# A change to a kernel

A Trainium2 kernel in raw Bass. Each change is traced through the code before it is run; then its result is given, and at the end why.

## The inputs

From the reference program:

~~~python
D_MODEL = 2048
BATCH = 1
SEQ = 256
DEPTH = 2
DEC_BATCH = 8
DEC_SEQ = 1
PAST_LEN = 2048
PAGE_SIZE = 128
N_A_LAYERS = DEPTH // 2
N_B_LAYERS = DEPTH - N_A_LAYERS
RMS_EPS = 1e-6
D_POOL = D_MODEL
POOL_WINDOWS = (2, 4, 8, 16)
N_POOL_GROUPS = len(POOL_WINDOWS)
POOL_GROUP_DIM = D_POOL // N_POOL_GROUPS
POOL_STATE = max(POOL_WINDOWS) - 1
HEAD_DIM = 128
DIL_PATTERNS = ((128, 1), (512, 4), (2048, 16))
N_DIL_GROUPS = len(DIL_PATTERNS)
HEADS_PER_GROUP = D_MODEL // 256
N_KV_HEADS = HEADS_PER_GROUP // 2
KV_DIM = N_KV_HEADS * HEAD_DIM
DIL_BLOCK = 128
MAX_WINDOW = max(w for w, _ in DIL_PATTERNS)
N_MEM = 256
MEM_HEADS = 4
MEM_HEAD_DIM = 128
MEM_DIM = MEM_HEADS * MEM_HEAD_DIM
D_FF = -(-8 * D_MODEL // (3 * 256)) * 256
kernel_name = 'yoco_pool_dilated_mem_decoder_step'
~~~

The reference program's inputs, by name, type and shape:

~~~text
x_prompt: float32 [1, 256, 2048]
x_sample: float32 [8, 1, 2048]
mem_prompt: float32 [1, 256, 2048]
state_pool: float32 [1, 8, 15, 2048]
cache_win_k: float32 [8, 2048, 4, 128]
cache_win_v: float32 [8, 2048, 4, 128]
cache_mem_k: float32 [2, 8, 256, 4, 128]
cache_mem_v: float32 [2, 8, 256, 4, 128]
norm_mix: float32 [2, 2048]
norm_mem_q: float32 [2, 2048]
norm_mem_kv: float32 [2, 2048]
norm_ffn: float32 [2, 2048]
pool_w_in: float32 [1, 2048, 2048]
pool_w_group: float32 [1, 4, 512, 512]
pool_scale: float32 [1, 2048]
pool_w_out: float32 [1, 2048, 2048]
norm_kv: float32 [2048]
w_k_shared: float32 [2048, 512]
w_v_shared: float32 [2048, 512]
dil_w_q: float32 [1, 2048, 3072]
dil_w_o: float32 [1, 1024, 2048]
mem_w_q: float32 [2, 2048, 512]
mem_w_k: float32 [2, 2048, 512]
mem_w_v: float32 [2, 2048, 512]
mem_w_o: float32 [2, 512, 2048]
ffn_w_gate: float32 [2, 2048, 5632]
ffn_w_up: float32 [2, 2048, 5632]
ffn_w_down: float32 [2, 5632, 2048]
norm_final: float32 [2048]
~~~

## The kernel

This version passes the check below. Parts that the changes do not touch are left out, as marked.

~~~python
from contextlib import ExitStack
import numpy as np
import concourse.bass as bass
from concourse import mybir
F32 = mybir.dt.float32
F32R = mybir.dt.float32r
ALU = mybir.AluOpType
ACT = mybir.ActivationFunctionType
AX = mybir.AxisListType
P = 128
D = 2048
DC = D // P
TP = 256
TS = 8
T = TP + TS
# ... lines 16 to 20 left out
NG = 3
# ... lines 22 to 25 left out
NST = 15
# ... lines 27 to 29 left out
BLK = 2048
NSPLIT = 4
PARTS = (16, 16, 12)
GAIN = {"memkv": (0, 16), "mix": (32, 48), "memq": (64, 80), "ffn": (96, 112), "kv": (128,), "final": (144,),
# ... lines 34 to 46 left out
N0, G0 = {}, {}
# ... lines 48 to 59 left out
for _l in range(2):
    CACHED += [((f"mk{_l}", i), s) for i, s in enumerate((9, 10, 5, 9))]
    CACHED += [((f"mv{_l}", i), s) for i, s in enumerate((0, 1, 2, 3))]
# ... lines 63 to 72 left out
KT0 = {"m0": 0, "m1": TS}
STORED = [64, 64, 128, 128, 192, 192]
GAINS_IN = 16 * 7
XHI = {"memkv0": 0, "mix0": 1}
XS0 = {"memq0": 0, "ffn0": 16, "kv": 32, "mix1": 48, "memq1": 64, "ffn1": 80}
# ... lines 78 to 84 stand in the diff
    with ctx:
        def sb(name, shape, dt=F32):
            return ctx.enter_context(nc.sbuf_tensor(name, shape, dt))
        def sem(name):
            return ctx.enter_context(nc.semaphore(name))
# ... lines 90 to 94 left out
        raw = sb("raw", [P, NSPLIT, BLK])
        kx = sb("kx", [P, 2 * BLK])
        x = sb("x", [P, DC, T])
        with nc.sbuf_tensor("xs", [P, DC, 2, T], F32R) as xs:
            pass
        xs_flat = sb("xs_flat", [P, DC * 2 * T])
        with nc.sbuf_tensor("hA", [P, 8, 2, T], F32R) as hA:
# ... lines 102 to 105 left out
        att = sb("att", [P, 16 * T])
# ... lines 107 to 112 left out
        ident = sb("ident", [P, P])
        ones = sb("ones", [P, P])
        gains = sb("gains", [P, 176])
        R = sb("R", [P, T])
        Rc = sb("Rc", [P, 3])
        ssq = sb("ssq", [P, 2, T])
        eps = sb("eps", [P, 1])
        small = sb("small", [P, 32])
        ssqc = sb("ssqc", [P, 6])
        memT = kx[:, :].rearrange("p (m t) -> p m t", m=DC)
        tmp = sb("tmp", [P, 2360])
        qd = att[:, 0:12 * T].rearrange("p (a g h t) -> p a g h t", a=2, g=NG, h=2)
        qm = att[:, 0:4 * T].rearrange("p (h t) -> p h t", h=NH_MEM)
        NJ = P + 1
        def sample_keys():
            return kx[:, 0:TS * NG * NJ].rearrange("p (g b j) -> p g b j", g=NG, b=TS)
        def sample_values_at(kv, g, b):
            if kv == KVH - 1:
                home, at = xs_flat, 1152 + g * 1024
            elif g == 0:
                home, at = (kx, TS * NG * NJ) if b < TS - 1 else (tmp, 2064 - (TS - 1) * P)
            else:
                home, at = ((mKT[:, 0].rearrange("p h t -> p (h t)"), mV[:, 0].rearrange("p c k -> p (c k)"))[g - 1], 0)
            return home, at + b * P
        rows_in, rows_turned = kx[:, 0:NG * MEMD], kx[:, NG * MEMD:2 * NG * MEMD]
        k_turned = nc.dram_tensor("k_turned", (NG * MEMD, TS * P), F32, kind="Internal").ap()
        def KTm(b):
            home, at = ((kx, 0), (att, 4 * T), (kx, BLK), (hA_flat, 8 * T))[b // 2]
            return home[:, at + (b % 2) * 1024:at + (b % 2 + 1) * 1024].rearrange("p (h j) -> p h j", h=NH_MEM)
        QzD = att[:, 3168:3552].rearrange("p (k g b c) -> p k g b c", k=KVH, g=NG, b=TS)
        QzM = att[:, 3936:4064].rearrange("p (b h c) -> p b h c", b=TS, h=NH_MEM)
# ... lines 144 to 147 left out
        U, Ta, Tb = (tmp[:, i * 2 * UP:(i + 1) * 2 * UP].rearrange("p (m t) -> p m t", m=2) for i in range(3))
        wsum = tmp[:, 6 * UP:6 * UP + 128].rearrange("p (m b) -> p m b", m=DC)
        ut = kv_flat[:, 1024:1536].rearrange("p (m t) -> p m t", m=DC)
        ut_rows = kv_flat[:, 1536:2048]
        usm = tmp[:, 2200:2216].rearrange("p (m b) -> p m b", m=2)
        us2 = tmp[:, 2216:2232].rearrange("p (m b) -> p m b", m=2)
        invc = tmp[:, 2232:2296].rearrange("p (g t) -> p g t", g=4)
        stage = att[:, 0:1024]
        stage2 = att[:, 1024:2048]
        stage_u = kv_flat[:, 0:1024]
        zF = xs_flat[:, 0:16 * T].rearrange("p (j m t) -> p j m t", j=8, m=2)
        gain_rows = att[:, 2048:2304]
        VT = att[:, 2048:2048 + 4 * T].rearrange("p (h t) -> p h t", h=KVH)
        S = tmp[:, 0:1152]
# ... lines 162 to 167 left out
        PsDf = att[:, 3552:3552 + NG * NJ]
        PsD = PsDf.rearrange("p (g j) -> p g j", g=NG)
        PTzD = att[:, 3940:4036].rearrange("p (g b c) -> p g b c", g=NG, b=TS)
        OsD = att[:, 4036:4164]
# ... lines 172 to 174 left out
        stdc = sb("stdc", [P, 3])
        sq = sb("sq", [P, 2, T])
        Vsm = sq[0:TS, :, :].rearrange("p m t -> p (m t)")[:, 0:MEMD]
        sq_flat = sq[:, :, :].rearrange("p m t -> p (m t)")
        Vrep = sq_flat[:, 0:MEMD]
        scales = tmp[:, 2064:2320].rearrange("p (i q) -> p i q", i=2)
        PsM = sq[:, :, 0:TP]
        acc = ctx.enter_context(nc.psum_tensor("acc", [P, 4, 512], F32))
        ab = ctx.enter_context(nc.psum_tensor("ab", [P, 4, 512], F32))
# ... lines 184 to 187 left out
        turned = sem("turned")
# ... lines 189 to 193 left out
        stat_ready, std_ready = sem("stat_ready"), sem("std_ready")
# ... lines 195 to 197 left out
        sq_ready, sq_added = sem("sq_ready"), sem("sq_added")
# ... lines 199 to 206 left out
        kt_ready, kt_free = sem("kt_ready"), sem("kt_free")
        qz_ready = sem("qz_ready")
        v_used = sem("v_used")
        cached_in = [sem(f"cached_in{i}") for i in range(15)]
        rows_landed, keys_blocked, keys_stored = sem("rows_landed"), sem("keys_blocked"), sem("keys_stored")
        keys_landed, values_landed, last_values = sem("keys_landed"), sem("values_landed"), sem("last_values")
        y_ready = sem("y_ready")
        y_out = [sem("y_out0"), sem("y_out1")]
        rms_ready = sem("rms_ready")
        y_stored = sem("y_stored")
        stored = [sem("stored0"), sem("stored1")]
        out_done = sem("out_done")
        side_turned, side_free = sem("side_turned"), sem("side_free")
        vs_done = sem("vs_done")
# ... lines 221 to 272 left out
        def raw_as(slot, nk):
            return raw[:, slot, :].rearrange("p (k c) -> p k c", k=nk)
        def cached(key, j=0):
# ... lines 276 to 286 left out
            if key[0][0] == "m":
                home, at = {5: (hA_flat, 8 * T), 9: (kv_flat, 0), 10: (kx, BLK)}.get(s, (xs_flat, s * BLK))
                return home[:, at:at + BLK]
            raise KeyError(key)
        def load_cached(eng, key):
# ... lines 292 to 295 left out
            elif key == ("x", 0):
                eng.dma_start(cached(key), a["x_prompt"][0, 0:P, :]).then_inc(done, 16)
            elif key == ("x", 1):
                eng.dma_start(cached(key), a["x_prompt"][0, P:2 * P, :]).then_inc(done, 16)
            elif kind == "x":
                eng.dma_start(cached(key), a["x_sample"][:, 0, :].rearrange("b (h c) -> (b h) c", h=2)).then_inc(done, 16)
            elif kind == "state":
                rows = a["state_pool"][0].rearrange("b t c -> (b t) c")
                for j in range(2):
                    eng.dma_start(cached(key, j)[0:TS * NST, :], rows[:, 1024 * j:1024 * (j + 1)]).then_inc(done, 16)
            elif kind[0] == "m":
# ... lines 307 to 311 left out
        def landed(eng, n, half, more=0):
            eng.wait_ge(raw_in[n % NSPLIT][half], more * 4 + 16 * (n // NSPLIT + 1))
        def half_block(buf, n, half):
            return buf[:, n % NSPLIT, half * BLK // 2:(half + 1) * BLK // 2]
        def by_columns(n):
            name = [p for p, nb, _ in PHASES if nb and N0[p] <= n][-1]
            return name in ("grp", "mo0", "mo1", "f0d2", "f1d2", "doa", "dob")
# ... lines 319 to 326 stand in the diff
            return rows, dst[:, 1024 * j:1024 * (j + 1)], src, Rc[0:rows, c:c + 1]
        block = ctx.enter_context(nc.Block())
        @block.sync
        def _(eng):
            def load_block(n):
# ... lines 332 to 355 left out
            def cols(w, k0, nk, c):
# ... lines 357 to 366 left out
            while n < NBLOCKS:
                name = [p for p, nb, _ in PHASES if nb and N0[p] <= n][-1]
                if name in in_loop and n == N0[name]:
# ... lines 370 to 372 left out
                    if name[2] == "g":
                        loop_blocks(name, turns, per, lambda i, j: cols(
                            a["ffn_w_gate" if j < 2 else "ffn_w_up"][l], 8 * (j % 2), 8, i * 256 + f0 * P))
                    else:
                        loop_blocks(name, turns, per, lambda i, j: cols(
# ... lines 378 to 381 left out
                n += 1
                if n == NSPLIT:
                    load_cached(eng, ("x", 0))
                if n == NSPLIT + 2:
                    load_cached(eng, ("x", 2))
# ... lines 387 to 399 stand in the diff
            following = counter()
            def hi_half(n, half, more=0):
                landed(eng, n, half, more)
                nc.scalar.activation(half_block(whi, n, half), half_block(raw, n, half), ACT.Copy).then_inc(hi_ready, 1)
            def hi(n, more=0):
                for half in range(2):
                    hi_half(n, half, more)
            def upto(n):
                while at[0] <= min(n, NBLOCKS - 1):
                    hi(at[0])
                    at[0] += 1
            def root(k, width=T, cols=0):
                eng.wait_ge(stat_ready, k)
                if width:
                    last = nc.scalar.activation(std[:, 0:width], ab[:, 3, 0:width], ACT.Sqrt, bias=eps[:, :], scale=1.0 / D)
# ... lines 415 to 421 stand in the diff
                following(eng, nb_ready)
                for out, in_, b, d in parts:
                    last = nc.scalar.activation(out, in_, ACT.Exp, bias=small[:, b:b + 1], scale=SCALE,
                                                accum_out=small[:, d:d + 1])
                last.then_inc(e_ready, 1)
            def side_copy(k, out):
                eng.wait_ge(side_turned, k + 1)
                rows, width = out.shape
                nc.scalar.copy(out, ab[0:rows, 0:2, :].rearrange("p b c -> p (b c)")[:, 0:width]).then_inc(side_free, 1)
# ... lines 431 to 435 left out
            def squares(gen, j, g):
                q = SQ0[gen]
                eng.wait_ge(acc_free, g + 1)
                if j > 1 or j and q:
                    eng.wait_ge(sq_added, 8 * q + j - 1)
                nc.scalar.activation((sq if j else ssq)[:, :, :], x[:, 2 * j:2 * j + 2, :], ACT.Square).then_inc(sq_ready, 1)
# ... lines 442 to 456 left out
            def memory_keys_turned(l, b):
                eng.wait_ge(kt_ready, KT0[f"m{l}"] + b + 1)
                src = ab[:, 0:2, :] if b < 4 else acc[:, 2 * (G0[f"mq{l}"] % 2):2 * (G0[f"mq{l}"] % 2) + 2, :]
# ... lines 460 to 469 left out
            def mem_attention(l):
# ... lines 471 to 476 left out
                def samples_exp(q):
                    softmax_exp([(PsM[:, q, :], acc[:, sc + q, 0:TP], 16 + q, 20 + q)])
# ... lines 479 to 532 left out
            eng.dma_start(ident[:, :], a["c_ident"]).then_inc(ident_in, 16)
# ... lines 534 to 538 left out
            eng.wait_ge(turned, TURN0["memload0"] + 2)
# ... lines 540 to 566 left out
            nc.scalar.activation(stdc[:, 0:2], ssqc[:, 0:2], ACT.Sqrt, bias=eps[:, :], scale=1.0 / D).then_inc(std_ready, 1)
# ... lines 568 to 613 left out
            for m in range(0, DC, 2):
# ... lines 615 to 621 left out
            def dil_exp(h):
                c = 2 * (h == NH - 1)
                softmax_exp([(part, part, c + i, 4 + c + i) for i, part in enumerate(scores_of(h))])
# ... lines 625 to 634 left out
            def last_scales(h):
                eng.wait_ge(inverse_ready, h - 5)
                for i in range(2):
                    d = 12 + 2 * (h == NH - 1) + i
                    last = nc.scalar.activation(scales[:, i, :], ident[:, :], ACT.Copy, scale=small[:, d:d + 1])
# ... lines 640 to 666 left out
            high_items("ffn1", 1)
            ffn(1)
            for j in range(8):
                upto(N0["f1d2"] + 3 * (j // 2) + 4)
                squares("final", j, G0["f1d2"] + j)
# ... lines 672 to 678 stand in the diff
                rows, dst, src, r = output_item(k)
                nc.scalar.activation(dst, src, ACT.Copy, scale=r).then_inc(y_out[1], 1)
        @block.tensor
        def _(eng):
            mm = nc.tensor.matmul
# ... lines 684 to 689 left out
            def products(out, s, col, tile, first, last):
                hi_, lo_ = tile
                w_hi, w_lo = whi[:, s, col:col + P], wlo[:, s, col:col + P]
                mm(out, w_hi, hi_, start=first, stop=False)
                mm(out, w_hi, lo_, start=False, stop=False)
                return mm(out, w_lo, hi_, start=False, stop=last)
# ... lines 696 to 704 left out
            def pair_item(n, g, nb, tile, ready=None, nmore=0, gmore=0, width=T, after_first=None, halves=None):
                item_free(g, gmore)
                for i in range(nb):
                    for k in range(8):
                        if k % 4 == 0:
                            block_ready(n + i, k // 4, nmore)
                        if ready is not None:
                            ready(8 * i + k)
                        for m in range(2):
                            last = products(acc[:, 2 * (g % 2) + m, 0:width], (n + i) % NSPLIT, k * 256 + m * P,
# ... lines 715 to 721 left out
            def pair_phase(name, items, nb, tile, ready=None, width=T, after_first=None):
                for j in range(items):
                    pair_item(N0[name] + nb * j, G0[name] + j, nb, tile, ready if j == 0 else None, width=width,
                              after_first=after_first if j == 0 else None)
            def pair_loop(name, turns, items, tile, ready=None):
                with eng.Fori(0, turns) as i:
                    for j in range(items):
                        pair_item(N0[name] + 2 * j, G0[name] + j, 2, tile, ready if j == 0 else None,
                                  nmore=2 * items * i, gmore=items * i)
            def quad_item(n, g, nb, tile, ready, after_first=None):
                for i in range(nb):
                    block_ready(n + i, 1)
                    for m in range(4):
                        if i == 0 and m % 2 == 0:
                            item_free(g + m // 2)
                        for k in range(4):
                            if m == 0 and ready is not None:
                                ready(4 * i + k)
                            last = products(acc[:, 2 * ((g + m // 2) % 2) + m % 2, 0:T], (n + i) % NSPLIT,
# ... lines 741 to 743 left out
            def value_phase(name, tile, ready, after=None, after_block=0):
                n, g = N0[name], G0[name]
                item_free(g)
                for i in range(4):
                    s = (n + i) % NSPLIT
                    for k in range(4):
                        if k % 2 == 0:
                            eng.wait_ge(hi_ready, 2 * (n + i) + k // 2 + 1)
                        if ready is not None:
                            ready(4 * i + k)
                        w_hi = whi[:, s, k * 512:(k + 1) * 512]
                        for c in range(2):
                            x_hi, x_lo = (part[:, c * P:(c + 1) * P] for part in (tile or xtile)(4 * i + k))
                            mm(acc[:, 2 * (g % 2) + c, :], x_hi, w_hi, start=i == k == 0, stop=False)
                            mm(acc[:, 2 * (g % 2) + c, :], x_lo, w_hi, start=False, stop=False)
                    for k in range(4):
# ... lines 760 to 762 left out
                        for c in range(2):
                            x_hi = (tile or xtile)(4 * i + k)[0][:, c * P:(c + 1) * P]
                            last = mm(acc[:, 2 * (g % 2) + c, :], x_hi, w_lo, start=False, stop=i == 3 and k == 3)
# ... lines 766 to 769 left out
            def side_turn(k, parts):
                if k:
                    eng.wait_ge(side_free, k)
                for rows, j, n, src in parts:
                    last = nc.tensor.transpose(ab[0:rows, j // 4, (j % 4) * P:(j % 4) * P + n],
                                               src, ident[0:src.shape[0], 0:src.shape[0]])
                last.then_inc(side_turned, 1)
            def turn_item(g, parts):
                item_free(g)
                for rows, j, n, src in parts:
                    last = nc.tensor.transpose(acc[0:rows, 2 * (g % 2) + j // 4, (j % 4) * P:(j % 4) * P + n],
                                               src, ident[0:src.shape[0], 0:src.shape[0]])
                last.then_inc(turned, 1)
            def row_statistics(k, d, samples):
                eng.wait_ge(diag_ready, d)
                for c in range(2):
                    last = mm(ab[:, 3, c * P:(c + 1) * P], ones[:, :], sq_flat[:, c * P:(c + 1) * P], start=True, stop=True)
                if samples:
                    last = mm(ab[:, 3, TP:T], ones[:, :], ssq[:, 0, 0:TS], start=True, stop=True)
                last.then_inc(stat_ready, 1)
            def statistics(gen):
                q = SQ0[gen]
                eng.wait_ge(sq_added, 8 * (q + 1))
# ... lines 793 to 801 stand in the diff
                n, g = N0[f"mq{l}"], G0[f"mq{l}"]
                h0, k0 = H0[f"m{l}"], KT0[f"m{l}"]
                sc, vo = 2 * (g % 2), 2 * ((g + 1) % 2)
                def scores(h):
                    eng.wait_ge(acc_free, g + h // 2 + 1)
                    if h == 0:
                        eng.wait_ge(kt_free, k0 + 4)
                    if h >= 2:
                        eng.wait_ge(e_ready, E0[f"m{l}"] + h - 1)
                    for q in range(2):
                        last = mm(ab[:, h % 2, q * TP:(q + 1) * TP], qm[:, h, q * P:(q + 1) * P], mKT[:, l, h, :],
                                  start=True, stop=True)
                    last.then_inc(s_ready, 1)
                def turn_probabilities(h):
                    following(eng, p_ready)
                    for k in range(2):
                        for q in range(2):
                            last = nc.tensor.transpose(ab[:, 2, k * TP + q * P:k * TP + (q + 1) * P],
                                                       Pm[:, h % 2, q, k * P:(k + 1) * P], ident[:, :])
                    last.then_inc(t_ready, 1)
                def weigh(h):
# ... lines 823 to 825 left out
                    out = acc[:, vo + 1, 0:TP] if h % 2 else ab[:, 3, 0:TP]
                    for k in range(2):
                        last = mm(out, mV[:, l, k, h * P:(h + 1) * P], PTm[:, k, :], start=k == 0, stop=k == 1)
                    last.then_inc(o_ready, 1)
                def turn_keys(b):
# ... lines 831 to 834 left out
                    elif b:
                        eng.wait_ge(kt_free, k0 + b)
                    rows = cached(key).rearrange("p (b k c) -> p b k c", b=2, k=2)
                    for h in range(NH_MEM):
                        for k in range(2):
                            j = 2 * h + k
                            dst = (ab[:, j // 4] if b < 4 else acc[:, sc + j // 4])[:, (j % 4) * P:(j % 4 + 1) * P]
                            last = nc.tensor.transpose(dst, rows[:, b % 2, k, h * P:(h + 1) * P], ident[:, :])
                    last.then_inc(kt_ready, 1)
                def sample_scores(q):
                    eng.wait_ge(qz_ready, l + 1)
                    eng.wait_ge(kt_free, k0 + TS)
                    for h in range(NH_MEM):
                        for b in range(4 * q, 4 * q + 4):
                            r = 32 * (b % 4)
                            last = mm(acc[r:r + NH_MEM, sc + q, 0:TP], QzM[:, b, h, :], KTm(b)[:, h, :],
# ... lines 851 to 853 left out
                def turn_samples(q):
                    following(eng, p_ready)
                    for k in range(2):
                        last = nc.tensor.transpose(ab[:, q, k * P:(k + 1) * P], PsM[:, q, k * P:(k + 1) * P], ident[:, :])
                    last.then_inc(t_ready, 1)
                def sample_values(q, between=None):
# ... lines 860 to 862 left out
                    for k in range(2):
                        for h in range(NH_MEM):
                            for b in range(4 * q, 4 * q + 4):
                                rows = cached((f"mv{l}", b // 2)).rearrange("p (b k c) -> p b k c", b=2, k=2)
                                r = 32 * (b % 4)
                                last = mm(acc[r:r + NH_MEM, vo + q, 0:P], PTzM[:, k, b, h, :],
                                          rows[:, b % 2, k, h * P:(h + 1) * P], start=k == h == 0, stop=k == 1 and h == NH_MEM - 1)
# ... lines 870 to 873 left out
                def turn_outputs(q):
                    following(eng, os_ready)
                    nc.tensor.transpose(ab[:, q, TP:TP + P], Os[:, q, :], ident[:, :]).then_inc(t_ready, 1)
# ... lines 877 to 927 left out
            def dil_out(h):
# ... lines 929 to 931 left out
                mm(ab[:, head_bank(h), P:TP], V[:, 1, v], PT[:, TP:TP + P], start=False, stop=True).then_inc(o_ready, 1)
# ... lines 933 to 950 left out
            def dil_sample_values(kv):
                following(eng, pt_ready)
                eng.wait_ge(*((values_landed, 64 * (kv + 1)) if kv < KVH - 1 else (last_values, 48)))
                for g in range(NG):
                    for q in range(2):
                        for i in range(4):
                            b = 4 * q + i
                            home, at = sample_values_at(kv, g, b)
# ... lines 959 to 961 left out
            def dil_turn_outputs(kv):
                following(eng, os_ready)
                nc.tensor.transpose(ab[:, sample_bank(kv), P:2 * P], OsD, ident[:, :]).then_inc(t_ready, 1)
# ... lines 965 to 975 left out
            def last_head_out(h):
# ... lines 977 to 979 left out
                mm(ab[:, head_bank(h), P:TP], V[:, 1, v], PT[:, TP:TP + P], start=False, stop=True).then_inc(last_out, 1)
# ... lines 981 to 1026 left out
            for i in range(12):
                mm(acc[:, 3, 0:P], ones[:, :], ones[:, :], start=True, stop=True)
# ... lines 1029 to 1033 left out
            def keep_busy(n):
                for _ in range(n):
                    mm(ab[:, 3, 0:P], ones[:, :], ones[:, :], start=True, stop=True)
# ... lines 1037 to 1040 left out
            nc.tensor.transpose(ab[:, 0, 0:P], gain_rows[:, 0:P], ident[:, :])
            nc.tensor.transpose(ab[:, 0, P:P + 48], gain_rows[0:48, P:2 * P], ident[0:48, 0:48]).then_inc(gains_turned, 1)
            cached_landed(eng, ("mem", 1))
            item_free(G0["memload1"])
            for m in range(8):
                last = nc.tensor.transpose(acc[:, m // 4, (m % 4) * P:(m % 4 + 1) * P],
                                           cached(("mem", 1))[:, m * P:(m + 1) * P], ident[:, :])
                if m % 4 == 3:
                    last.then_inc((first_turned, turned)[m // 4], 1)
# ... lines 1050 to 1078 left out
            def turn_output(k):
                c, j = divmod(k, 2)
                g = G0["y"] + k
                eng.wait_ge(y_ready, 4 * j + 4)
                if k < 2:
# ... lines 1084 to 1096 stand in the diff
                    g_, d_ = f"f{l}g{part}", f"f{l}d{part}"
                    turns = PARTS[part] // 2
                    if part == 0:
                        pair_item(N0[g_], G0[g_], 2, xtile, xs_wait(f"ffn{l}"), after_first=lambda: statistics(f"ffn{l}"))
                        pair_item(N0[g_] + 2, G0[g_] + 1, 2, xtile)
# ... lines 1102 to 1109 left out
                    else:
                        for q in range(4):
                            if l == 1 and q == 3:
                                turn_output(2)
# ... lines 1114 to 1122 left out
            def turn_shared(k, of, g):
                eng.wait_ge(acc_free, g + 2)
                side_turn(SIDE[k], [(P, 4 * c + h, P, of[:, h, c * P:(c + 1) * P]) for c in range(2) for h in range(KVH)])
            def turn_shared_samples(k, of):
                side_turn(SIDE[k] + 1, [(TS, h, P, of[:, h, TP:T]) for h in range(KVH)])
# ... lines 1128 to 1145 left out
            dil_last()
            pair_phase("doc", 4, 1, htile)
            mem_layer(1)
            eng.wait_ge(y_ready, 4)
            turn_output(0)
            eng.wait_ge(sq_added, 8 * SQ0["final"] + 6)
# ... lines 1152 to 1159 stand in the diff
            at = [0]
            following = counter()
            def lo(n, more=0):
                for half in range(2):
                    eng.wait_ge(hi_ready, more * 2 + (2 * n + half + 1))
                    v.tensor_tensor(half_block(wlo, n, half), half_block(raw, n, half), half_block(whi, n, half).bitcast(F32),
                                    ALU.subtract).then_inc(lo_ready, 1)
            def upto(n):
                while at[0] <= min(n, NBLOCKS - 1):
                    lo(at[0])
                    at[0] += 1
            def block_used(n, more=0, half=2):
                eng.wait_ge(half_used, more * 2 + (2 * n + half))
            def banks(g, width=T):
                return acc[:, 2 * (g % 2):2 * (g % 2) + 2, 0:width]
            def columns(g):
                return acc[:, 2 * (g % 2):2 * (g % 2) + 2, :].rearrange("p b (s c) -> p (b s) c", c=P)
            def twice(ap):
                return ap.rearrange("p (o t) -> p o t", o=1).to_broadcast([P, 2, ap.shape[1]])
            def rms(k, width=T, cols=0, signal=None):
                eng.wait_ge(std_ready, k + 1)
                if width:
                    v.reciprocal(R[:, 0:width], std[:, 0:width])
# ... lines 1183 to 1189 stand in the diff
            def split_x(gain, m0, width=T):
                def dst(m, part):
                    return xs[:, m, part, 0:width]
                for m in (m0, m0 + 1):
                    v.tensor_scalar(dst(m, 0), x[:, m, 0:width], gains[:, gain + m:gain + m + 1], None, ALU.mult)
                eng.drain()
                for m in (m0, m0 + 1):
                    v.scalar_tensor_tensor(out=dst(m, 1), in0=x[:, m, 0:width], scalar=gains[:, gain + m:gain + m + 1],
                                           in1=dst(m, 0).bitcast(F32), op0=ALU.mult, op1=ALU.subtract).then_inc(xs_ready, 1)
# ... lines 1199 to 1204 left out
            def add_x(g, m0):
                dst = x[:, m0:m0 + 2, :]
                v.tensor_tensor(dst, banks(g), dst, ALU.add).then_inc(acc_free, 1)
            def final_tiles(m0):
                eng.drain()
                for m in (m0, m0 + 1):
                    c = GAIN["final"][0] + m
                    last = v.tensor_scalar(xg[:, m, :], x[:, m, :], gains[:, c:c + 1], None, ALU.mult)
                last.then_inc(y_ready, 1)
            def split_h(h, t, src, tn=2):
# ... lines 1215 to 1219 left out
            v.memset(ones[:, :], 1.0).then_inc(ones_ready, 1)
            v.memset(eps[:, :], EPS)
            v.memset(ab[:, :, :], 0.0).then_inc(zeros_ready, 1)
            def memory_turned(g, c, j):
                eng.wait_ge(turned, g + 1)
                v.tensor_copy(memT[:, 8 * j:8 * j + 8, c * P:(c + 1) * P], columns(g)).then_inc(acc_free, 1)
# ... lines 1226 to 1228 left out
            v.tensor_copy(memT[:, 0:4, P:2 * P], acc[:, 0, :].rearrange("p (s c) -> p s c", c=P)).then_inc(first_copied, 1)
            eng.wait_ge(turned, G0["memload1"] + 1)
            v.tensor_copy(memT[:, 4:8, P:2 * P], acc[:, 1, :].rearrange("p (s c) -> p s c", c=P)).then_inc(acc_free, 1)
# ... lines 1232 to 1242 left out
            def diagonals(c0):
# ... lines 1244 to 1249 left out
                for c in range(2):
                    last = v.tensor_scalar(sq_flat[:, c * P:(c + 1) * P], ident[:, :], ssqc[:, c0 + c:c0 + c + 1], None, ALU.mult)
# ... lines 1252 to 1256 left out
            def memory_values(l):
                g = G0[f"memv{l}"]
                block_used(N0[f"memv{l}"] + 3)
                for c in range(2):
                    last = v.tensor_scalar(mV[:, l, c, :], acc[:, 2 * (g % 2) + c, :], Rc[:, c:c + 1], None, ALU.mult)
# ... lines 1262 to 1273 left out
            def state_turned(j):
                eng.wait_ge(side_turned, SIDE["st"] + j + 1)
                for q in range(2):
                    w = 2 << (2 * j + q)
                    rows = side_columns[:, 4 * q:4 * q + 4, 0:TS * NST].rearrange("p s (b t) -> p s b t", t=NST)
# ... lines 1279 to 1307 left out
            eng.wait_ge(stat_ready, STAT["mem"])
# ... lines 1309 to 1312 left out
            v.tensor_reduce(ssq[:, 0, 0:TS], squares.rearrange("p m b -> p b m"), AX.X, ALU.add).then_inc(diag_ready, 1)
# ... lines 1314 to 1337 left out
            for j in range(8):
# ... lines 1339 to 1356 left out
                for i in range(gi + 1):
                    dst, first = (Ta, Tb)[i % 2], 2 * step - 1
# ... lines 1359 to 1405 left out
            def samples_out(bank, heads, q):
                src = bank.rearrange("p (m r) -> p r m", r=32)[:, 0:heads, :]
                dst = [hA[:, 0:heads, part, TP + 4 * q:TP + 4 * q + 4] for part in range(2)]
# ... lines 1409 to 1411 left out
            def mem_attention(l):
# ... lines 1413 to 1439 left out
                def samples_turned(q):
                    following(eng, t_ready)
                    cols = ab[:, q, 0:2 * P].rearrange("p (k m r) -> p k m r", k=2, r=32)
                    dst = PTzM.rearrange("p k b h c -> p k b (h c)")
# ... lines 1444 to 1446 left out
                def samples_rows(q):
                    eng.wait_ge(v_used, VU0[f"m{l}"] + 4 * q + 4)
                    v.tensor_copy(Os[:, q, :], acc[:, 2 * ((g + 1) % 2) + q, 0:P]).then_inc(os_ready, 1)
# ... lines 1450 to 1504 left out
            def ffn(l, gen):
                for part in range(3):
# ... lines 1507 to 1538 left out
                    if part < 2:
                        nd, gd = N0[f"f{l}d{part}"], G0[f"f{l}d{part}"]
                        with eng.Fori(0, 4) as i:
                            for j in range(2):
# ... lines 1543 to 1545 left out
                                dst = x[:, bass.ds(4 * i + 2 * j, 2), :]
                                v.tensor_tensor(dst, banks(gd + j), dst, ALU.add).then_inc(acc_free, 1)
# ... lines 1548 to 1635 left out
            def dil_samples_turned(bank=3):
                following(eng, t_ready)
                cols = ab[:, bank, 0:NG * P].rearrange("p (g i r) -> p g i r", g=NG, r=32)
# ... lines 1639 to 1647 left out
            def dil_samples_out(kv, bank=3):
                following(eng, t_ready)
                src = ab[:, bank, P:2 * P].rearrange("p (i q h) -> p q h i", q=16, h=2)[:, 0:2]
                dst = [hA[:, 2 * kv:2 * kv + 2, part, TP:T].rearrange("p h (q i) -> p q h i", q=2) for part in range(2)]
                v.tensor_copy(dst[0], src)
                eng.drain()
                v.tensor_tensor(dst[1], src, dst[0].bitcast(F32), ALU.subtract).then_inc(h_ready, 1)
# ... lines 1655 to 1679 left out
            for hp in range(4):
                for j in range(6):
                    n, g = N0["dq"] + 6 * hp + j, G0["dq"] + 3 * hp + j // 2
                    upto(n + 2)
                    if j % 2:
                        block_used(n)
                        dst = qd[:, hp % 2, j // 2]
                        v.tensor_tensor(dst, banks(g), twice(R[:, :]), ALU.mult).then_inc(acc_free, 1)
                        eng.drain()
                        for q in range(2):
                            v.tensor_copy(QzD[:, hp, j // 2, 4 * q:4 * q + 4, 2 * q:2 * q + 2],
                                          dst[:, :, TP + 4 * q:TP + 4 * q + 4].rearrange("p h b -> p b h"))
                    if j == 5:
                        v.tensor_copy(sample_keys()[:, :, :, P],
                                      KT[:, hp, TP:T].rearrange("p (o b) -> p o b", o=1).to_broadcast([P, NG, TS]))
# ... lines 1695 to 1699 left out
            def last_inverses(h):
                d = 12 + 2 * (h == NH - 1)
                following(eng, e_ready)
                v.reciprocal(small[:, d:d + 2], small[:, d - 8:d - 6]).then_inc(inverse_ready, 1)
# ... lines 1704 to 1738 left out
                if j in (1, 3):
                    upto(N0["doc"] + j // 2 + 1)
                if j > 3:
                    upto(N0["doc"] + min(j - 1, 5))
            low_tiles("memq1", DC - 2)
# ... lines 1744 to 1750 stand in the diff
        @block.gpsimd
        def _(eng):
            gp = nc.gpsimd
            def add_squares(gen):
                q = SQ0[gen]
                for j in range(1, 7 if gen == "final" else 8):
                    eng.wait_ge(sq_ready, 8 * q + j + 1)
                    gp.tensor_tensor(ssq[:, :, :], ssq[:, :, :], sq[:, :, :], ALU.add).then_inc(sq_added, 1)
                    eng.drain()
                if gen != "final":
                    gp.tensor_tensor(ssq[:, 0, :], ssq[:, 0, :], ssq[:, 1, :], ALU.add).then_inc(sq_added, 1)
# ... lines 1762 to 1780 left out
            def quadrant(rows, j, first=0, n=32):
                return rows[32 * j + first:32 * j + first + n, :]
            def store_keys(dst, rows, done):
                for j in range(4):
                    eng.dma_start(dst[:, :, 32 * j:32 * j + 32].rearrange("(b t) h d -> t h b d", t=32),
                                  quadrant(rows, j).rearrange("t (h b d) -> t h b d", h=4, d=32)).then_inc(done, 16)
            for j, name in enumerate(("norm_mem_kv", "norm_mix", "norm_mem_q", "norm_ffn")):
# ... lines 1788 to 1793 left out
            for j in range(4):
                src = [quadrant(ut_rows, j, r, n).rearrange("t (m d) -> t m d", d=32) for r, n in ((0, NST), (NST, TS))]
                dst = [rows.rearrange("t (m d) -> t m d", d=P)[:, :, 32 * j:32 * j + 32]
                       for rows in (pool_p[0, 0], pool_s[0, :, NST - 1, :])]
                for k in range(2):
                    eng.dma_start(dst[k], src[k]).then_inc(stored[j % 2], 16)
# ... lines 1800 to 1804 left out
            def natural_rows(of, g, cols, b):
                return of[b, PAST - WIN_KEYS * DILS[g]:PAST].rearrange("(p q) h d -> p q (h d)", q=DILS[g])[:, 0, cols]
            for b in range(TS):
# ... lines 1808 to 1812 left out
                for j in range(4):
                    dst = k_turned.rearrange("(x t) (b j s) -> t b j x s", t=32, j=4, s=32)[:, b, j]
                    eng.dma_start(dst, quadrant(rows_turned, j).rearrange("t (x s) -> t x s", s=32)).then_inc(keys_stored, 16)
# ... lines 1816 to 1819 left out
            def load_values(kv):
                for g, d in enumerate(DILS):
                    src = a["cache_win_v"][:, PAST - WIN_KEYS * d:PAST, kv, :].rearrange("b (p q) d -> p q b d", q=d)[:, 0]
                    for b0, b1 in ((0, TS - 1), (TS - 1, TS)) if g == 0 and kv < KVH - 1 else ((0, TS),):
                        home, at = sample_values_at(kv, g, b0)
# ... lines 1825 to 1891 left out
~~~

## The check

Each version is built for the chip and then run in the instruction-level simulator with its race detector on. The run must end, and the outputs must be finite and agree with the reference within bounds. A version can fail by a data race, a semaphore race, a deadlock, NaN or inf, wrong values, a read of memory that it has not written, or a refusal by the build. The simulator fills memory that was never written with NaN and refuses most reads of bytes that still belong to an earlier tile. The race detector takes semaphore waits and drains, with what follows from them, as order. Queue order serves between TensorE's matmuls and transposes, except in the row-tile case below; on another engine it does not order a compute instruction's write after an earlier compute instruction's read, whatever the distance. It also counts as data races, when nothing orders them, two engines on one PSUM bank and 32-partition quadrant, reads included; two matmuls from different row tiles of one tiling mode into one bank and quadrant; and two Pool instructions in which different Q7 cores both read or both write the same 16 partitions, the cores being counted from each operand's start partition. A wait on an engine's compute instruction covers its earlier compute instructions. Most reads of SBUF or PSUM bytes last written under another tensor's name are refused, padding included.

## Change 1, to the kernel above

~~~diff
--- before.py
+++ after.py
@@ -78,7 +78,7 @@
 SIDE = {"xs": 0, "xt": 1, "st": 5, "vt": 7}
 SQ0 = {"memq0": 0, "ffn0": 1, "kv": 2, "memq1": 3, "ffn1": 4, "final": 5}
 STAT = {"mem": 1, "mix0": 2, "memq0": 3, "ffn0": 4, "kv": 5, "memq1": 6, "ffn1": 7, "final": 8}
-OUT_TURN = (2, 3, 1, 4, 5, 6)
+OUT_TURN = (2, 3, 1, 4, 5)
 def trunk(nc, a, o):
     (y_p, y_s, pool_p, pool_s, wk_p, wv_p, k_s, v_s, mem_k_p, mem_v_p) = o
     ctx = ExitStack()
@@ -319,8 +319,10 @@
         xg = xs_flat[:, 0:DC * T].rearrange("p (m t) -> p m t", m=DC)
         def output_item(k):
             c, j = divmod(k, 2)
-            rows, dst = (P, raw[:, c, :]) if c < 2 else (TS, att[0:TS, 0:D])
             g = G0["y"] + k
+            if c == 2:
+                return 4 * TS, att[0:4 * TS, 0:512], acc[0:4 * TS, 2 * (g % 2), 0:512], Rc[0:4 * TS, 2:3]
+            rows, dst = P, raw[:, c, :]
             banks = ab if c == 1 else acc
             at = 2 * j if c == 1 else 2 * (g % 2)
             src = banks[0:rows, at:at + 2, :].rearrange("p b c -> p (b c)")
@@ -387,13 +389,15 @@
                     load_cached(eng, ("x", 1))
                 if n == NSPLIT + 3:
                     load_cached(eng, ("state", 0))
-            for c in range(3):
-                dst, src = (y_p[0, c * P:(c + 1) * P, :], raw[:, c, :]) if c < 2 else (y_s[:, 0, :], att[0:TS, 0:D])
+            for c in range(2):
+                if c == 1:
+                    eng.wait_ge(y_out[0], 3)
+                    eng.dma_start(y_s.rearrange("b o (m c) -> (b o m) c", m=4), att[0:4 * TS, 0:512]).then_inc(y_stored, 16)
                 for k in range(2):
                     eng.wait_ge(y_out[k], c + 1)
                     cols = slice(k * 1024, (k + 1) * 1024)
-                    eng.dma_start(dst[:, cols], src[:, cols]).then_inc(y_stored, 16)
-            eng.wait_ge(y_stored, 16 * 6)
+                    eng.dma_start(y_p[0, c * P:(c + 1) * P, cols], raw[:, c, cols]).then_inc(y_stored, 16)
+            eng.wait_ge(y_stored, 16 * 5)
         @block.scalar
         def _(eng):
             at = [0]
@@ -415,7 +419,7 @@
                 if cols:
                     last = nc.scalar.activation(stdc[:, 0:2], ab[:, 3, 300:302], ACT.Sqrt, bias=eps[:, :], scale=1.0 / D)
                 if cols == 3:
-                    last = nc.scalar.activation(stdc[0:TS, 2:3], ab[0:TS, 3, 302:303], ACT.Sqrt, bias=eps[0:TS, :],
+                    last = nc.scalar.activation(stdc[0:4 * TS, 2:3], ab[0:4 * TS, 3, 302:303], ACT.Sqrt, bias=eps[0:4 * TS, :],
                                                 scale=1.0 / D)
                 last.then_inc(std_ready, 1)
             def softmax_exp(parts):
@@ -672,7 +676,7 @@
             upto(NBLOCKS - 1)
             nc.scalar.preload_act_table(ACT.Sqrt)
             root(STAT["final"], 0, 3)
-            for k in range(1, 6, 2):
+            for k in (1, 3):
                 eng.wait_ge(turned, TURN0["y"] + OUT_TURN[k])
                 if k == 1:
                     eng.wait_ge(rms_ready, 1)
@@ -793,9 +797,11 @@
                 mm(ab[:, 3, 0:T], ones[:, :], ssq[:, 0, :], start=True, stop=True).then_inc(stat_ready, 1)
             def final_statistics(of, first):
                 for c in range(3):
-                    tn = P if c < 2 else TS
+                    tn = P if c < 2 else 4 * TS
                     for m in range(2):
-                        last = mm(ab[0:tn, 3, 300 + c:301 + c], of[:, m, c * P:c * P + tn], ones[:, 0:1],
+                        columns = of[:, m, c * P:c * P + P] if c < 2 else of[:, m, TP:T].rearrange(
+                            "p (b o) -> p b o", o=1).to_broadcast([P, TS, 4])
+                        last = mm(ab[0:tn, 3, 300 + c:301 + c], columns, ones[:, 0:1],
                                   start=first and c == m == 0, stop=not first and m == 1, skip_group_check=True)
                 return last
             def mem_attention(l):
@@ -1084,13 +1090,17 @@
                     item_free(g)
                 elif k == 3:
                     eng.wait_ge(std_ready, STAT["final"] + 1)
-                elif k > 3:
-                    eng.wait_ge(y_out[k % 2], 1)
-                rows, t0 = (P, c * P) if c < 2 else (TS, TP)
                 at = 2 * j if c == 1 else 2 * (g % 2)
                 for m in range(8):
-                    last = nc.tensor.transpose((ab if c == 1 else acc)[0:rows, at + m // 4, (m % 4) * P:(m % 4 + 1) * P],
-                                               xg[:, 8 * j + m, t0:t0 + rows], ident[:, :])
+                    last = nc.tensor.transpose((ab if c == 1 else acc)[:, at + m // 4, (m % 4) * P:(m % 4 + 1) * P],
+                                               xg[:, 8 * j + m, c * P:(c + 1) * P], ident[:, :])
+                last.then_inc(turned, 1)
+            def turn_output_samples():
+                eng.wait_ge(y_ready, 8)
+                eng.wait_ge(y_out[0], 1)
+                for m in range(4):
+                    last = nc.tensor.transpose(acc[0:4 * TS, 2 * ((G0["y"] + 4) % 2), m * P:(m + 1) * P],
+                                               xg[:, m:DC:4, TP:T].rearrange("p m b -> p b m"), ident[:, :])
                 last.then_inc(turned, 1)
             def ffn(l):
                 for part in range(3):
@@ -1152,8 +1162,9 @@
             final_statistics(ssq, True)
             eng.wait_ge(sq_ready, 8 * SQ0["final"] + 8)
             final_statistics(sq, False).then_inc(stat_ready, 1)
-            for k in (1, 3, 4, 5):
-                turn_output(k)
+            turn_output(1)
+            turn_output(3)
+            turn_output_samples()
         @block.vector
         def _(eng):
             v = nc.vector
@@ -1183,7 +1194,7 @@
                 if cols:
                     v.reciprocal(Rc[:, 0:2], stdc[:, 0:2])
                 if cols == 3:
-                    last = v.reciprocal(Rc[0:TS, 2:3], stdc[0:TS, 2:3])
+                    last = v.reciprocal(Rc[0:4 * TS, 2:3], stdc[0:4 * TS, 2:3])
                     if signal is not None:
                         last.then_inc(signal, 1)
                 eng.drain()
@@ -1744,7 +1755,7 @@
             mem_layer(1)
             ffn(1, None)
             rms(STAT["final"], 0, 3, rms_ready)
-            for k in range(0, 6, 2):
+            for k in (0, 2, 4):
                 eng.wait_ge(turned, TURN0["y"] + OUT_TURN[k])
                 rows, dst, src, r = output_item(k)
                 v.tensor_scalar(dst, src, r, None, ALU.mult).then_inc(y_out[0], 1)
~~~

### Trace

1. The hunks in order.
 - `OUT_TURN` loses its sixth entry.
 - `output_item(4)` becomes 32 rows by 512 columns: `att[0:32, 0:512]`, one `acc` bank, `Rc[0:32, 2:3]`.
 - Sync stores `y_s` with one DMA inside the c == 1 trip; `y_stored` target goes from 96 to 80.
 - `root` widens the third Sqrt to 32 partitions.
 - Scalar's output loop becomes (1, 3).
 - `final_statistics` takes 32 sample columns through a zero-step broadcast.
 - `turn_output` drops its sample case; `turn_output_samples` is new (4 transposes, waits on `y_ready` and `y_out[0]`).
 - The TensorE tail calls 1, 3, samples.
 - `rms` widens its third reciprocal to 32 partitions.
 - Vector's loop becomes (0, 2, 4).

2. Does `turned` still match `OUT_TURN = (2, 3, 1, 4, 5)`? TensorE issues item 2 inside `ffn` under `l == 1 and q == 3`. Item 0 follows after `eng.wait_ge(y_ready, 4)`, then items 1, 3 and the samples, so the increments are 1: item 2, 2: item 0, 3: item 1, 4: item 3, 5: samples. The five entries give exactly these. Vector's order 0, 2, 4 waits for 2, 1, 5; Scalar's order 1, 3 waits for 3, 4. No later user of `turned` is printed after the "y" items. The counts agree.

3. Row layout. The transpose input is `xg[:, m:DC:4, TP:T].rearrange("p m b -> p b m")`, with shape [128, 8, 4]. Column r = 4b + q is sample b, chunk m + 4q. For m = 0, q = 0..3 the chunks are 0, 4, 8, 12; for m = 3 they are 3, 7, 11, 15. Output columns m*128 to m*128 + 127 of row 4b + q therefore hold channels 512q + 128m onward. The destination `y_s.rearrange("b o (m c) -> (b o m) c", m=4)` has row 4b + q at offset 2048b + 512q with 512 contiguous elements. The two orders coincide, so no channel is permuted.

4. Does row r get the right norm? `of[:, m, TP:T]` is [128, 8]; it is viewed as [128, 8, 1] and broadcast to [128, 8, 4]. Column 4b + o is sample b, matching step 3. The products with `ones[:, 0:1]` write `ab[0:32, 3, 302:303]`. Sqrt then reads 0:32 into `stdc[0:32, 2:3]` with `eps[0:4 * TS, :]`, the reciprocal reads 0:32, and `Rc[0:32, 2:3]` is consumed. Every widened read has a 32-row writer under the same name; `eps` is set on all 128 partitions.

5. Does accumulation work on rows 8..31 of bank 3? The only start is at c = m = 0, with 128 output partitions, so it clears the whole bank in all four quadrants. The Trainium skill's PSUM page says bits are set per quadrant and column. Column 302 stays clear until the first c = 2 product, which overwrites; the second adds. The later call with `sq` starts nothing and adds two more. Rows 8..31 previously lay in the same written quadrant, but now receive real data from the first product, so no old value leaks in.

6. PSUM reuse for samples. With g = `G0["y"] + 4`, the bank is 2*(g % 2), the first of item 0's two banks, since 4 is even. Item 1 uses the other `acc` pair, and items 2 and 3 use `ab` 0-1 and 2-3. Can TensorE write while Vector still reads item 0? `eng.wait_ge(y_out[0], 1)` covers that, because Vector's first `y_out[0]` increment is item 0's `tensor_scalar`. Scalar may be reading item 1 or 3 then, in other banks, so the old `y_out[1]` wait is no longer needed.

7. Does item 3 keep its guard? `elif k == 3: eng.wait_ge(std_ready, STAT["final"] + 1)` stays. In `root`, the increment attaches to `last`, the widened third Sqrt when cols == 3. Scalar's reads of `ab` bank 3 end before the transposes overwrite it.

8. Data readiness of `xg`. `eng.wait_ge(y_ready, 8)` needs all eight `final_tiles` calls, one increment per pair of chunks, 16 chunks in all. Sample items read chunks 0..15 even at m = 0, so 8 rather than 4 is needed, and 8 is what is waited for.

9. Could the tail deadlock? The samples need `y_out[0]` = 1, which needs `turned` at item 0's value and the reciprocals. Item 0 was issued earlier and the statistics come before the samples on TensorE. Vector's item 2 needs only value 1. Item 4 needs value 5, which depends on `y_out[0]` = 1 only. There is no cycle.

10. Sync trips. At c = 0 it waits for `y_out[0]` 1 and `y_out[1]` 1. At c = 1 it waits for `y_out[0]` 3, stores the samples, then passes `y_out[0]` 2 and waits for `y_out[1]` 2. Totals produced are 3 and 2. The stores are 2 + 1 + 2 = 5, which is 80 on `y_stored`. Only the final full total is waited on, so partial DMA increments cannot satisfy it early.

11. `att` target. The old writes covered 8 rows by 2048 columns from two engines; now Vector alone covers 32 rows by 512 columns. Earlier views of columns 0:512 (`qd`, `qm`, `stage`) span all partitions. Their uses are in projections, attention and early staging, before the last ffn and final statistics. Some `stage` waits are in left-out lines. The printed chain from attention through `turned` to item 4 orders the TensorE reads of `qm`.

12. Is Vector's read of `Rc` after its own write ordered? `rms` ends with `eng.drain()`. Scalar uses only `Rc` columns 0 and 1 for items 1 and 3, and `rms_ready` is raised on the last reciprocal.

13. Operand legality. The transposes have a stationary [128, 8, 4] with element steps 1 and 4T = 1056, an identity of 128 columns and a 32 by 128 output at partition 0, all fp32. Partition steps stay in dim 0. The statistics use a zero step in a later dim as stationary. Steps of 1056 are far below the 32768 that the Trainium skill's SBUF page names as failing the 16-bit field. Whether the builder demands a two-dimensional stationary is not shown; the skill describes operands as step/count pairs up to 4-D. All products use 128 rows, so no row-tile issue arises.

14. Weighing: channel order, statistics, counts and bank reuse all close on printed lines. The riskiest new access is the sample transpose into item 0's bank, closed by `eng.wait_ge(y_out[0], 1)`. The remaining doubt is the builder's acceptance of three-dimensional stationary operands. The forecast is that the version passes.

Verdict before the run: it passes the check (chance of passing: 84 in 100).

### Result

The version was refused by the build.

~~~text
AssertionError: matmul: the stationary operand (lhsT) lowers to [[528, 128], [1, 8], [0, 4]], which must be a [K, M] pattern with exactly one free dimension (got 3 dims including the partition dim); slice or rearrange lhsT so its free dims merge (the compiler back end: "RHS AP can only have one free dimension")
  line 1900, in kernel: trunk(nc, aps, outs)
  line 685, in trunk: @block.tensor
  line 1162, in _: final_statistics(ssq, True)
  line 804, in final_statistics: last = mm(ab[0:tn, 3, 300 + c:301 + c], columns, ones[:, 0:1],
~~~

## Trying a fix

The message refuses a stationary operand with more than one free dimension. In `final_statistics`, `of[:, m, TP:T]` broadcast to `[P, TS, 4]` lowers to partition pair [528, 128] and free pairs [1, 8] and [0, 4]; a step of 1 and a step of 0 cannot merge. The change's c == 2 operand set it off. The sample transposes repeat the slip: `xg[:, m:DC:4, TP:T]`, rearranged to "p b m", has free pairs [1, 8] and [1056, 4]. A repair that keeps the change's 32 rows and its one store of `y_s` has to supply 32 evenly stepped columns for both, in row order 4b + q. Slicing cannot supply them, so Vector must lay them out. The half of `xs_flat` behind `xg` held `xs` tiles with the same last readers, and needs no new allocation.

~~~diff
--- before.py
+++ after.py
@@ -318,4 +318,6 @@
             return name in ("grp", "mo0", "mo1", "f0d2", "f1d2", "doa", "dob")
         xg = xs_flat[:, 0:DC * T].rearrange("p (m t) -> p m t", m=DC)
+        sample_tiles = xs_flat[:, DC * T:DC * T + DC * TS]
+        sample_squares = xs_flat[:, DC * T + DC * TS:DC * T + DC * TS + 8 * TS]
         def output_item(k):
             c, j = divmod(k, 2)
@@ -797,10 +799,7 @@
                 mm(ab[:, 3, 0:T], ones[:, :], ssq[:, 0, :], start=True, stop=True).then_inc(stat_ready, 1)
             def final_statistics(of, first):
-                for c in range(3):
-                    tn = P if c < 2 else 4 * TS
+                for c in range(2):
                     for m in range(2):
-                        columns = of[:, m, c * P:c * P + P] if c < 2 else of[:, m, TP:T].rearrange(
-                            "p (b o) -> p b o", o=1).to_broadcast([P, TS, 4])
-                        last = mm(ab[0:tn, 3, 300 + c:301 + c], columns, ones[:, 0:1],
+                        last = mm(ab[:, 3, 300 + c:301 + c], of[:, m, c * P:c * P + P], ones[:, 0:1],
                                   start=first and c == m == 0, stop=not first and m == 1, skip_group_check=True)
                 return last
@@ -1097,9 +1096,9 @@
                 last.then_inc(turned, 1)
             def turn_output_samples():
-                eng.wait_ge(y_ready, 8)
+                eng.wait_ge(y_ready, 10)
                 eng.wait_ge(y_out[0], 1)
                 for m in range(4):
                     last = nc.tensor.transpose(acc[0:4 * TS, 2 * ((G0["y"] + 4) % 2), m * P:(m + 1) * P],
-                                               xg[:, m:DC:4, TP:T].rearrange("p m b -> p b m"), ident[:, :])
+                                               sample_tiles[:, 4 * TS * m:4 * TS * (m + 1)], ident[:, :])
                 last.then_inc(turned, 1)
             def ffn(l):
@@ -1162,5 +1161,10 @@
             final_statistics(ssq, True)
             eng.wait_ge(sq_ready, 8 * SQ0["final"] + 8)
-            final_statistics(sq, False).then_inc(stat_ready, 1)
+            final_statistics(sq, False)
+            eng.wait_ge(y_ready, 10)
+            for k in range(2):
+                last = mm(ab[0:4 * TS, 3, 302:303], sample_squares[:, 4 * TS * k:4 * TS * (k + 1)], ones[:, 0:1],
+                          start=False, stop=k == 1, skip_group_check=True)
+            last.then_inc(stat_ready, 1)
             turn_output(1)
             turn_output(3)
@@ -1755,5 +1759,15 @@
             mem_layer(1)
             ffn(1, None)
-            rms(STAT["final"], 0, 3, rms_ready)
+            eng.drain()
+            v.tensor_copy(sample_tiles.rearrange("p (m b q) -> p m b q", m=4, b=TS),
+                          xg[:, :, TP:T].rearrange("p (q m) b -> p m b q", m=4))
+            for k, of in enumerate((ssq, sq)):
+                if k == 0:
+                    eng.wait_ge(sq_added, 8 * SQ0["final"] + 6)
+                else:
+                    eng.wait_ge(sq_ready, 8 * SQ0["final"] + 8)
+                planes = [of[:, m, TP:T].rearrange("p (b o) -> p b o", o=1).to_broadcast([P, TS, 4]) for m in range(2)]
+                v.tensor_tensor(sample_squares[:, 4 * TS * k:4 * TS * (k + 1)].rearrange("p (b o) -> p b o", o=4),
+                                planes[0], planes[1], ALU.add).then_inc(y_ready, 1)
             for k in (0, 2, 4):
                 eng.wait_ge(turned, TURN0["y"] + OUT_TURN[k])
~~~

Both stationary operands become 32 contiguous columns, so the refusal should go. Rows keep order 4b + q in tiles and norms. `y_ready` rises from 8 to 10, and TensorE waits for 10 before reading either copy; Vector's waits need only squares and sums that finish without it, so no cycle appears. Columns 4224 to 4415 fit in `xs_flat`'s 8448. The remaining risks are a left-out use of that half, the four-dimensional copy, and a second fault hidden by the build refusal. Chance of passing: 80 in 100.

The patched version read memory that it had not written, or went out of bounds.

~~~text
RuntimeError: Attempt to read data for sbuf tensor Rc (id: 26) accessed memory that's uninitialized
~~~

### A second try, on top of the first

The run shows that the refusal is gone and that the first patch fell short. Its last edit searched for the line `rms(STAT["final"], 0, 3, rms_ready)` and put the copies in its place without repeating it. Nothing printed then writes column 2 of `Rc`: item 4 on Vector waits for `turned` and reads `Rc[0:4 * TS, 2:3]`, which is the uninitialized read that the message names. Columns 0 and 1 hold only the earlier memory values, so items 0 and 2 would scale with the wrong norms, and Scalar's wait for `rms_ready` at item 1 would have no increment. The call has to return between the copies and the output loop: Scalar's roots need `stat_ready`, and TensorE raises that only after `y_ready` has reached 10.

~~~diff
--- before.py
+++ after.py
@@ -1770,4 +1770,5 @@
                 v.tensor_tensor(sample_squares[:, 4 * TS * k:4 * TS * (k + 1)].rearrange("p (b o) -> p b o", o=4),
                                 planes[0], planes[1], ALU.add).then_inc(y_ready, 1)
+            rms(STAT["final"], 0, 3, rms_ready)
             for k in (0, 2, 4):
                 eng.wait_ge(turned, TURN0["y"] + OUT_TURN[k])
~~~

With the call back, the two reciprocals write `Rc[:, 0:2]` and `Rc[0:4 * TS, 2:3]`, `rms_ready` is raised, and the drain in `rms` orders Vector's own reads. The call stands after both increments of `y_ready`, so Vector, TensorE and Scalar wait in a chain without a cycle. The run stopped at `Rc`, so a race or a wrong value in the samples could still show; the row order and the tile bounds speak against a wrong value. Chance of passing: 87 in 100.

The patched version passed the check.

The run confirms that the patched version builds and passes the check; it was not run on a chip. The patch cures both operands, though no run tested the transpose hunk alone. That `xs_flat` behind `xg` has "the same last readers" was a guess at left-out lines. The first try says that Vector must lay the columns out; Vector was a choice, since Scalar and Pool can also copy within SBUF. Given up: the c == 2 products no longer follow each statistics call but wait for Vector's sums. The wait for `y_ready` 10 in `turn_output_samples` repeats an earlier one.

## Why change 1 failed

The deciding rule comes from the message: outside the DoubleRow modes, the builder takes a stationary operand only if its dims after the partition merge into one, which two dims of more than one element each do only when the outer step equals the inner step times the inner count. Before the change the sample operands were plain runs of eight columns, `of[:, m, c * P:c * P + tn]` and `xg[:, 8 * j + m, t0:t0 + rows]`, with one free dimension each. The build stopped before it reached `turn_output_samples`, so a refusal of its old operand is likely but not run.

The second fault came from the first patch, not from the change. Its rule: the simulator refuses most reads of bytes that no instruction has written, Vector's read of `Rc` among them.

On a chip. The build refuses this version, so no program exists and nothing reaches a chip.

The trace in hindsight. Step 13 reached the right place and, while saying that the builder's demand was not shown, leaned on evidence that could not settle it. It wrote that the skill "describes operands as step/count pairs up to 4-D" and tested step size against the 16-bit field. That encoding gives what an operand can hold, not what the builder accepts for lhsT. Step 14 kept the doubt but still forecast a pass.

The printed code gave a warning: the matmul and transpose calls printed in full pass one contiguous column run as stationary, such as `of[:, m, c * P:c * P + P]`, `xg[:, 8 * j + m, t0:t0 + rows]` and `w_hi`. The two changed operands were the exceptions. The one-free-dimension rule itself is not printed before the message.

Step 8 is wrong that the sample transposes read chunks 0..15 even at m = 0: by step 3 that one reads chunks 0, 4, 8 and 12. The wait for 8 was still right there, since the transposes at m = 2 and m = 3 read chunks 14 and 15. In the patched version Vector's copy reads all the chunks, and TensorE waits for 10. Step 9 is wrong that value 5 of `turned` depends on `y_out[0]` = 1 only: TensorE also waits for `y_ready` 8 before the samples and for `std_ready` before item 3, which it issues first. Step 10's waits are as the code has them, and its totals 3, 2 and 80 recount correctly. Step 3's channel order also holds.

To carry over. When a change gives a TensorE matmul outside the DoubleRow modes a stationary operand with more than one free dimension, by a broadcast, a permutation or a slice, reduce it to step/count pairs and check that the free dimensions merge into one. The general operand encoding does not show that the builder accepts more for lhsT.
